# A change to a kernel

A Trainium2 kernel in Tile. Each change is traced through the code before it is run; then its result is given, and at the end why.

## The inputs

From the reference program:

~~~python
D_MODEL = 1024
BATCH = 1
SEQ = 1024
DEPTH = 1
GRID_W = 64
CTX_LEN = 256
A_HEADS = 4
A_DK = 128
A_DV = 128
A_KW = A_HEADS * A_DK
A_VW = A_HEADS * A_DV
A_CHUNK = 16
B_WIDTH = 1024
B_HEADDIM = 64
B_HEADS = B_WIDTH // B_HEADDIM
B_GROUPS = 4
B_HPG = B_HEADS // B_GROUPS
B_STATE = 128
B_CONV = 5
B_CONV_CH = B_WIDTH + 2 * B_GROUPS * B_STATE
B_CHUNK = 128
IN_SIZES = (A_KW, A_KW, A_KW, A_VW, A_VW, B_WIDTH, B_CONV_CH, B_HEADS, B_HEADS, D_MODEL, D_MODEL)
IN_COLS = sum(IN_SIZES)
IN_SPLITS = tuple(int(s) for s in np.cumsum(IN_SIZES)[:-1])
DN_ALPHA = (2 * DEPTH) ** 0.25
DN_BETA = (8 * DEPTH) ** -0.25
LN_EPS = 1e-5
RMS_EPS = 1e-6
F_FLOOR = 1e-30
kernel_name = "hybrid_hgrn2_ssd_prefix_dit"
_first_inputs = setup_inputs
_narrow_inputs = setup_inputs
~~~

The reference program's inputs, by name, type and shape:

~~~text
x: float32 [1, 1024, 1024]
c: float32 [1, 1024]
ctx: float32 [1, 256, 1024]
c_ctx: float32 [1024]
w_mod: float32 [1, 1024, 3072]
b_mod: float32 [1, 3072]
w_in: float32 [1, 1024, 7712]
a_lb_logits: float32 [2, 1, 512]
a_norm_w: float32 [1, 128]
b_conv_w: float32 [1, 5, 2048]
b_conv_b: float32 [1, 2048]
b_dt_bias: float32 [1, 2, 16]
b_a_log: float32 [1, 2, 16]
b_d: float32 [1, 16]
b_norm_w: float32 [1, 1024]
w_proj_a: float32 [1, 512, 1024]
w_proj_b: float32 [1, 1024, 1024]
w_out: float32 [1, 1024, 1024]
ln_g: float32 [1, 1024]
ln_b: float32 [1, 1024]
~~~

## The kernel

This version passes the check below. Parts that the changes do not touch are left out, as marked.

~~~python
import numpy as np
import concourse.bass as bass
from concourse import mybir
P = 128
D = 1024
KT = D // P
L = 1024
LC = 256
NT = L // P
NTC = LC // P
NTA = NT + NTC
ROW = 64
DN_ALPHA = 2.0 ** 0.25
LN_EPS = 1e-5
RMS_EPS = 1e-6
F_FLOOR = 1e-30
AH = 4
BH = 16
BG = 4
HPG = 4
O_Q, O_FF, O_FB, O_I, O_G, O_Z, O_X, O_DT, O_GA, O_GB = (
    0, 512, 1024, 1536, 2048, 2560, 3584, 5632, 5664, 6688)
LEVELS = (1, 2, 4, 8, 16, 32, 64)
AHEAD = 600
AHEAD = 600
AHEAD = 600
F32 = mybir.dt.float32
F32R = mybir.dt.float32r
U8 = mybir.dt.uint8
AF = mybir.ActivationFunctionType
ALU = mybir.AluOpType
PSUM = bass.MemoryType.PSUM
DRAM = bass.MemoryType.DRAM
C_ID, C_LE, C_GE, C_ONE, C_SEL, C_TOT = 0, 128, 256, 384, 512, 576
def constants():
    r = np.arange(P)
    cols = [np.eye(P), r[:, None] <= r[None, :], r[:, None] >= r[None, :], np.ones((P, P)),
            np.tile(np.eye(NT).reshape(1, -1), (P, 1))]
    x = r[:, None] ^ r[None, :]
    masks = [(x >= h) & (x < 2 * h) for h in LEVELS]
    return (np.concatenate([np.asarray(a, np.float32) for a in cols], axis=1),
            np.concatenate(masks, axis=1).astype(np.float32))
def sub(t, base, dims):
    return bass.AP(t.tensor, t.offset + base, [list(t.ap[0])] + [list(d) for d in dims])
def hybrid(tc, x, c, ctx, c_ctx, w_mod, b_mod, w_in, lb_logits, a_norm_w, conv_w, conv_b, dt_bias,
           a_log, b_d, b_norm_w, w_pa, w_pb, w_o, ln_g, ln_b, consts, masks, out):
    from contextlib import ExitStack
    nc = tc.nc
    V, S, T, G = nc.vector, nc.scalar, nc.tensor, nc.gpsimd
    x2, ctx2 = x[0], ctx[0]
    w_in3 = w_in[0].rearrange("(k p) c -> p k c", p=P)
# ... lines 52 to 55 left out
    def pool(st, name, bufs=1, **kw):
        return st.enter_context(tc.tile_pool(name=name, bufs=bufs, **kw))
    with root:
        cp = pool(root, "const")
        wp = pool(root, "wstream", 2)
# ... lines 61 to 63 left out
        def pj(name):
            return ps.tile([P, 512], F32, tag="pj", bufs=3, name=name)
        def sc(name):
            return ps.tile([P, 512], F32, tag="sc", bufs=5, name=name)
        def h4(name, dtype=F32, shape=(P, L)):
            return hp.tile(list(shape), dtype, tag="h4", bufs=20, name=name)
        def ahead(n=AHEAD):
            return tc.high_priority(offset=n)
        cst = cp.tile([P, C_TOT], F32, name="cst")
        nc.sync.dma_start(cst, consts)
        ident = cst[:, C_ID:C_ID + P]
        m_le = cst[:, C_LE:C_LE + P]
        m_ge = cst[:, C_GE:C_GE + P]
        ones = cst[:, C_ONE:C_ONE + P]
        sel = lambda i: cst[:, C_SEL + i * NT:C_SEL + (i + 1) * NT]
        epsr = cp.tile([P, 1], F32, name="epsr")
        V.memset(epsr, RMS_EPS)
        epsl = cp.tile([P, 1], F32, name="epsl")
        V.memset(epsl, LN_EPS)
        ya_d = dp.tile([AH * P, L], F32, name="ya_d")
        yb_d = dp.tile([D, L], F32, name="yb_d")
        ga_d = dp.tile([D, L], F32, name="ga_d")
        gb_d = dp.tile([D, L], F32, name="gb_d")
        cum_d = dp.tile([2, BH, L], F32, name="cum_d")
        ecum_d = dp.tile([2, BH, L], F32, name="ecum_d")
        def split(raw, hi, lo):
            S.copy(hi, raw)
            V.tensor_tensor(lo, raw, hi, ALU.subtract)
        def load_w(src, kn, n, name):
            with ahead():
                raw = wp.tile([P, kn, n], F32, tag="wr", name=name + "r")
                hi = wp.tile([P, kn, n], F32R, tag="wh", name=name + "h")
                lo = wp.tile([P, kn, n], F32R, tag="wl", name=name + "l")
                nc.sync.dma_start(raw, src)
                split(raw, hi, lo)
            return hi, lo
        def mm3(dst, pairs, first=True, last=True):
            n = len(pairs)
            for i, ((ah, al), (bh, bl)) in enumerate(pairs):
                T.matmul(dst, ah, bh, start=(first and i == 0), stop=False)
                T.matmul(dst, al, bh, start=False, stop=False)
                T.matmul(dst, ah, bl, start=False, stop=(last and i == n - 1))
# ... lines 106 to 108 left out
        parts_l = [(0, 512), (512, 512)]
        parts_a = parts_l + [(L, LC)]
        def hsl(k, t0, n):
            if t0 < L:
                return hh[k][:, t0:t0 + n], hl[k][:, t0:t0 + n]
            return hc[k // 4][:, k % 4, :], hc[2 + k // 4][:, k % 4, :]
        def w_col(col, name):
            return load_w(w_in3[:, :, col:col + P], KT, P, name)
        def proj(col, parts, name, w=None):
            hi, lo = w or w_col(col, name)
            for t0, n in parts:
                acc = pj(f"{name}_{t0}")
                mm3(acc[:, :n], [((hi[:, k, :], lo[:, k, :]), hsl(k, t0, n)) for k in range(KT)])
                yield t0, n, acc[:, :n]
        with ExitStack() as st:
            sp = pool(st, "stage")
            nrow = 73
            rows = sp.tile([P, P], F32, name="rows")
# ... lines 127 to 134 left out
            rows2 = sp.tile([P, P], F32, name="rows2")
            S.dma_start(rows2[:80, :], conv_w[0].rearrange("t (b p) -> (t b) p", p=P))
            bd8 = sp.tile([8, 2], F32, name="bd8")
            S.dma_start(bd8, b_d[0].rearrange("(j i) -> j i", i=2))
            bdr = sp.tile([8, 2, 64], F32, name="bdr")
            V.tensor_copy(bdr, bd8[:].unsqueeze(2).broadcast_to([8, 2, 64]))
            wms, xs = {}, {}
            def load_mod(k):
                wms[k] = sp.tile([P, KT, 2, P], F32, tag="wm", bufs=3, name=f"wm{k}")
                for s_ in range(2):
                    nc.sync.dma_start(wms[k][:, :, s_, :], w_mod3[:, :, s_, k * P:(k + 1) * P])
            def load_x(src, i, n):
                for j in range(n):
                    xt = sp.tile([P, D], F32, name=f"xt{i + j}")
                    r = (i + j) % NT
                    nc.sync.dma_start(xt, src[r * P:(r + 1) * P, :])
                    xs[i + j] = xt
            load_mod(0)
            load_x(x2, 0, 4)
            w_ff = w_col(O_FF, "f00")
            load_mod(1)
            w_fb = w_col(O_FB, "f10")
            load_x(x2, 4, 4)
            load_mod(2)
            load_x(ctx2, 8, 2)
            par = cp.tile([P, 176], F32, name="par")
            tp = sc("tp")
            T.transpose(tp[:, :nrow], rows[:nrow, :], ident[:nrow, :nrow])
# ... lines 163 to 172 left out
            cact = cp.tile([P, 16], F32, name="cact")
# ... lines 174 to 177 left out
            modc = cp.tile([P, 2, KT, 2], F32, name="modc")
            for k in range(KT):
# ... lines 180 to 185 left out
                mrow = sp.tile([2, 256], F32, tag="mrow", bufs=2, name=f"mrow{k}")
# ... lines 187 to 192 left out
                for t0, n in parts_a:
# ... lines 194 to 197 left out
                    hm = sp.tile([P, 512], F32, tag="hm", bufs=3, name=f"hm{t0}_{k}")
# ... lines 199 to 206 left out
            sm = sp.tile([P, 8], F32, name="sm")
            mx = sp.tile([P, 8], F32, name="mx")
            lbc = cp.tile([P, 8], F32, name="lbc")
            oml = cp.tile([P, 8], F32, name="oml")
# ... lines 211 to 221 left out
        NQ = 2 * NTA * BH
        DT = tp_.tile([P, 2, NTA, BH], F32, name="DT")
        NCU = tp_.tile([P, 2, NTA, BH], F32, name="NCU")
        WU = tp_.tile([P, 2, NTA, BH], F32, name="WU")
        DEC = tp_.tile([P, 2, NTA, BH], F32, name="DEC")
        gst = ExitStack()
        gp = pool(gst, "gla")
        mk8 = gp.tile([P, len(LEVELS) * P], U8, name="mk8")
        mk = gp.tile([P, L], F32, tag="KX", bufs=2, name="mk")[:, :len(LEVELS) * P]
        nc.sync.dma_start(mk, masks)
        V.tensor_copy(mk8, mk)
        NA = NTA * P
        def gt(tag, bufs, shape, name):
            return gp.tile([P] + list(shape), F32, tag=tag, bufs=bufs, name=name)
        def a_proj(h, pre=None):
            u = {}
            Tt = gt("T", 2, [2, NA], f"T{h}")
            for d, o in ((0, O_FF), (1, O_FB)):
                if pre is None:
                    gen = proj(o + h * P, parts_a, f"f{d}{h}")
                else:
                    gen = [(t0, n, pre[1][d, t0][:, :n]) for t0, n in parts_l]
                    gen += list(proj(0, parts_a[2:], f"f{d}{h}", w=pre[0][d]))
                for t0, n, acc in gen:
                    with ahead():
                        S.activation(Tt[:, d, t0:t0 + n], acc, AF.Sigmoid)
                V.tensor_scalar(Tt[:, d, :], Tt[:, d, :], oml[:, d * 4 + h:d * 4 + h + 1],
                                lbc[:, d * 4 + h:d * 4 + h + 1], ALU.mult, ALU.add)
            u["T"] = Tt
            vt = gt("vt", 2, [NTA, P], f"vt{h}")
            for t0, n, acc in proj(O_I + h * P, parts_a, f"i{h}"):
                with ahead():
                    iT = gt("kt", 3, [512], f"iT{h}_{t0}")
                    S.copy(iT[:, :n], acc)
                tv = sc(f"tv{h}_{t0}")
                for i in range(n // P):
                    T.transpose(tv[:, i * P:(i + 1) * P], iT[:, i * P:(i + 1) * P], ident)
                S.copy(vt[:, t0 // P:(t0 + n) // P, :], tv[:, :n].rearrange("p (a b) -> p a b", b=P))
            u["v"] = vt
            q = gt("q", 2, [L], f"q{h}")
            for t0, n, acc in proj(O_Q + h * P, parts_l, f"q{h}"):
                with ahead():
                    S.copy(q[:, t0:t0 + n], acc)
            u["q"] = q
            return u
        def a_gate(h):
            gs = gt("ky", 2, [L], f"gs{h}")
            for t0, n, acc in proj(O_G + h * P, parts_l, f"g{h}"):
                with ahead():
                    S.activation(gs[:, t0:t0 + n], acc, AF.Silu)
            return gs
        def a_scan(h, u):
            Tt, vt, q = u["T"], u["v"], u["q"]
            K = gt("K", 1, [2, NA], f"K{h}")
            S.activation(K, Tt, AF.Identity, scale=-1.0, bias=1.0)
            V.tensor_scalar(Tt, Tt, F_FLOOR, None, ALU.max)
            Q = gt("Q", 1, [2, L], f"Q{h}")
            for d in range(2):
                V.tensor_tensor(Q[:, d, :], q, Tt[:, 1 - d, :L], ALU.mult)
            kk = gt("ky", 2, [L], f"kk{h}")
            V.tensor_tensor(kk, K[:, 0, :L], K[:, 1, :L], ALU.add)
            PT = gt("PT", 1, [L], f"PT{h}")
            for b in range(2):
                pd = sc(f"pd{h}_{b}")
                for i in range(4):
                    t = (b * 4 + i) * P
                    T.matmul(pd[:, i * P:(i + 1) * P], kk[:, t:t + P], q[:, t:t + P], start=True, stop=True)
                S.copy(PT[:, b * 512:(b + 1) * 512], pd)
            Ka, Qa, Ta = K[:], Q[:], Tt[:]
            for li, lv in enumerate(LEVELS):
                w = 2 * lv
                KX = gt("KX", 2, [L], f"KX{h}_{lv}")
# ... lines 294 to 307 left out
                V.tensor_tensor(qv, qv, sub(Ta, NA + lv, [[w, L // w], [-NA - lv, 2], [0, lv]]), ALU.mult)
                ta = sub(Ta, 0, [[NA, 2], [w, NA // w]])
                V.tensor_tensor(ta, ta, sub(Ta, lv, [[NA, 2], [w, NA // w]]), ALU.mult)
            Sa = gt("S", 1, [2, NT, P], f"S{h}")
            S0 = gt("S0", 1, [2, P], f"S0{h}")
            for d, order in ((0, (8, 9, 0, 1, 2, 3, 4, 5, 6)), (1, (9, 8, 7, 6, 5, 4, 3, 2, 1))):
                prev = None
                for b0 in range(0, 9, 4):
# ... lines 316 to 318 left out
                        T.transpose(tk[:, j * P:(j + 1) * P], K[:, d, i * P:(i + 1) * P], ident)
                    kt = gt("kt", 3, [512], f"kt{h}_{d}_{b0}")
                    S.copy(kt[:, :len(tiles) * P], tk[:, :len(tiles) * P])
                    ub = sc(f"ub{h}_{d}_{b0}")
                    for j, i in enumerate(tiles):
                        T.matmul(ub[:, j * P:(j + 1) * P], kt[:, j * P:(j + 1) * P], vt[:, i, :], start=True, stop=True)
                    for j, i in enumerate(tiles):
# ... lines 326 to 332 left out
                            nxt = Sa[:, d, dst, :]
                            V.scalar_tensor_tensor(nxt, prev, Tt[:, d, i * P:i * P + 1], uj, ALU.mult, ALU.add)
                        prev = nxt
            return PT, Sa, Q
        def rms_rows(ss, n, alloc, name):
            rs = cp.tile([NT, P], F32, tag="rs", bufs=1, name=f"rs_{name}")
            S.activation(rs, ss[:NT, :P], AF.Sqrt, scale=1.0 / n, bias=epsr[:NT, :])
            V.reciprocal(rs, rs)
            rd = dp.tile([NT, P], F32, name=f"rd_{name}")
            nc.sync.dma_start(rd, rs)
            rb = alloc(f"rb_{name}")
            nc.sync.dma_start(rb, bass.AP(rd.tensor, rd[:].offset, [[0, P], [1, L]]))
            return rb
        def a_out(h, u, PT, Sa, Q, gs):
            vt = u["v"]
            ss = sc(f"ss{h}")
            for b in range(2):
                po = sc(f"po{h}_{b}")
                for i in range(4):
                    t = b * 4 + i
                    o = po[:, i * P:(i + 1) * P]
                    T.matmul(o, vt[:, t, :], PT[:, t * P:(t + 1) * P], start=True, stop=False)
                    T.matmul(o, Sa[:, 0, t, :], Q[:, 1, t * P:(t + 1) * P], start=False, stop=False)
                    T.matmul(o, Sa[:, 1, t, :], Q[:, 0, t * P:(t + 1) * P], start=False, stop=True)
                osq = gt("kt", 3, [512], f"osq{h}_{b}")
                S.activation(osq, po, AF.Square)
                V.tensor_tensor(gs[:, b * 512:(b + 1) * 512], po, gs[:, b * 512:(b + 1) * 512], ALU.mult)
                for i in range(4):
                    t = b * 4 + i
                    T.matmul(ss[:NT, :P], sel(t), osq[:, i * P:(i + 1) * P], start=(t == 0), stop=(t == NT - 1))
            rb = rms_rows(ss, P, lambda n: gt("ky", 2, [L], n), f"a{h}")
            V.scalar_tensor_tensor(gs, gs, na_col, rb, ALU.mult, ALU.mult)
            nc.sync.dma_start(ya_d[h * P:(h + 1) * P, :], gs)
        def gate_proj(o, dst, b, alloc, name):
            for t0, n, acc in proj(o + b * P, parts_l, f"{name}{b}"):
                with ahead():
                    g = alloc(f"{name}{b}_{t0}")
                    S.activation(g, acc, AF.Sigmoid)
                    nc.sync.dma_start(dst[b * P:(b + 1) * P, t0:t0 + n], g)
        def time_steps():
            wd_r = wp.tile([P, KT, 32], F32, tag="wr", name="wd_r")
            nc.sync.dma_start(wd_r, w_in3[:, :, O_DT:O_DT + 32])
            wd = wp.tile([P, KT, 2, 32], F32R, tag="wh", name="wd")
            S.copy(wd[:, :, 0, :], wd_r)
            V.tensor_tensor(wd[:, :, 1, :], wd_r, wd[:, :, 0, :], ALU.subtract)
            dtp = gt("K", 1, [2, NA], "dtp")[:64, 0, :]
            for t0, n in parts_a:
                acc = pj(f"dt{t0}")
# ... lines 381 to 383 left out
                    T.matmul(acc[:64, :n], a, hi, start=(k == 0), stop=False)
                    T.matmul(acc[:64, :n], a, lo, start=False, stop=(k == KT - 1))
                S.copy(dtp[:, t0:t0 + n], acc[:64, :n])
            w1, w2 = gt("ky", 2, [L], "dtw1"), gt("ky", 2, [L], "dtw2")
            w3, w4 = gt("KX", 2, [L], "dtw3"), gt("KX", 2, [L], "dtw4")
            q4 = lambda a: a.rearrange("p (a b c) -> p a b c", a=2, b=NTA)
            dtf, e, sr = (w1[:, i * NQ:(i + 1) * NQ] for i in range(3))
# ... lines 391 to 398 left out
            for i in range(NTA):
                dst = ta[:, i * 64:(i + 1) * 64] if i < NT else tb[:, (i - NT) * 64:(i - NT + 1) * 64]
                T.transpose(dst, dtp[:, i * P:(i + 1) * P], ident[:64, :64])
            dtx = q4(dtf)
            for bank, i0, n in ((ta, 0, NT), (tb, NT, NTC)):
                half = lambda o: sub(bank[:], o, [[16, 2], [64, n], [1, BH]])
                S.copy(dtx[:, :, i0:i0 + n, :], half(0))
# ... lines 406 to 418 left out
            fl = lambda t: t[:].rearrange("p a b c -> p (a b c)")
            V.scalar_tensor_tensor(fl(DT), dtf, 0.0, ac, ALU.max, ALU.add)
            V.tensor_tensor(q4(daf), DT, bcast(an), ALU.mult)
            cu, to = sc("cu"), sc("to")
            N1 = NTA * BH
            T.matmul(cu[:, :N1], m_le, daf[:, :N1], start=True, stop=True)
            T.matmul(cu[:, N1:2 * N1], m_ge, daf[:, N1:], start=True, stop=True)
# ... lines 426 to 429 left out
            V.tensor_tensor(fl(WU), to[:, :NQ], CUf, ALU.subtract)
            S.activation(fl(WU), fl(WU), AF.Exp)
            V.tensor_tensor(fl(WU), fl(WU), fl(DT), ALU.mult)
            crow, erow = gt("Q", 1, [2, L], "crow")[:BH], gt("S", 1, [2, L], "erow")[:BH]
            for d in range(2):
                for b in range(2):
                    tr = sc(f"cr{d}{b}")
# ... lines 437 to 439 left out
                    S.activation(erow[:, d, b * 512:(b + 1) * 512], tr[:BH, :], AF.Exp)
            nc.sync.dma_start(cum_d[:].rearrange("d h t -> h d t"), crow)
            nc.sync.dma_start(ecum_d[:].rearrange("d h t -> h d t"), erow)
        u = a_proj(0, ((w_ff, w_fb), accs))
        time_steps()
        for h in range(AH):
            r = a_scan(h, u)
            gs = a_gate(h)
            a_out(h, u, *r, gs)
            if h + 1 < AH:
                u = a_proj(h + 1)
        for b in range(KT):
            gate_proj(O_GA, ga_d, b, lambda n: gt("kt", 3, [512], n), "ga")
        gst.close()
        sst = ExitStack()
        bp = pool(sst, "ssd")
        def bt_(tag, bufs, shape, name):
            return bp.tile([P] + list(shape), F32, tag=tag, bufs=bufs, name=name)
        def conv(acc, n, dst, blk, row, name):
            with ahead():
                raw = bt_("raw", 3, [512], f"rw{name}")
                S.copy(raw[:, :n], acc)
                S.activation(dst, acc, AF.Identity, scale=cw_col(2, blk), bias=cb_col(blk))
            d3 = dst.rearrange("p (a b) -> p a b", b=row)
            r3 = raw[:, :n].rearrange("p (a b) -> p a b", b=row)
            for t, o in ((0, -2), (1, -1), (3, 1), (4, 2)):
                a, z = max(0, -o), row - max(0, o)
                V.scalar_tensor_tensor(d3[:, :, a:z], r3[:, :, a + o:z + o], cw_col(t, blk), d3[:, :, a:z],
                                       ALU.mult, ALU.add)
            S.activation(dst, dst, AF.Silu)
        def b_proj(g):
            xc = bt_("xc", 2, [2, L], f"xc{g}")
            xcc = bt_("xcc", 1, [2, LC], f"xcc{g}")
            for j in range(2):
                blk = 2 * g + j
                for t0, n, acc in proj(O_X + blk * P, parts_a, f"x{blk}"):
                    dst = xc[:, j, t0:t0 + n] if t0 < L else xcc[:, j, :]
                    conv(acc, n, dst, blk, ROW if t0 < L else LC, f"x{blk}_{t0}")
            Bc = bt_("bc", 3, [L], f"B{g}")
            Bcc = bt_("bcc", 1, [LC], f"Bc{g}")
            for t0, n, acc in proj(O_X + D + g * P, parts_a, f"B{g}"):
                dst = Bc[:, t0:t0 + n] if t0 < L else Bcc[:]
                conv(acc, n, dst, 8 + g, ROW if t0 < L else LC, f"B{g}_{t0}")
            Cc = bt_("bc", 3, [L], f"C{g}")
            for t0, n, acc in proj(O_X + D + 512 + g * P, parts_l, f"C{g}"):
                conv(acc, n, Cc[:, t0:t0 + n], 12 + g, ROW, f"C{g}_{t0}")
            return dict(xc=xc, xcc=xcc, B=Bc, Bc=Bcc, C=Cc)
        def b_scan(g, u):
            xc, Bc, Cc = u["xc"], u["B"], u["C"]
            xt = bt_("xt", 1, [NT, 2 * P], f"xt{g}")
# ... lines 490 to 494 left out
                        src = xc[:, j, (i0 + i) * P:(i0 + i + 1) * P] if i0 < NT else u["xcc"][:, j, i * P:(i + 1) * P]
                        T.transpose(tx[:, i * 256 + j * P:i * 256 + (j + 1) * P], src, ident)
                S.copy(xt[:, i0:i0 + 2, :] if i0 < NT else xtc, tx[:].rearrange("p (a b) -> p a b", a=2))
            bt = bt_("ez", 4, [NT, P], f"bt{g}")
            btc = bt_("AM", 4, [NTC, P], f"btc{g}")
            for i0, n in ((8, 2), (0, 4), (4, 4)):
                tx = sc(f"bb{g}_{i0}")
                for i in range(n):
                    src = Bc[:, (i0 + i) * P:(i0 + i + 1) * P] if i0 < NT else u["Bc"][:, i * P:(i + 1) * P]
                    T.transpose(tx[:, i * P:(i + 1) * P], src, ident)
                S.copy(bt[:, i0:i0 + n, :] if i0 < NT else btc, tx[:, :n * P].rearrange("p (a b) -> p a b", a=n))
            x_tok = lambda i: xt[:, i, :] if i < NT else xtc[:, i - NT, :]
            b_tok = lambda i: bt[:, i, :] if i < NT else btc[:, i - NT, :]
            y = xc
            for j in range(2):
# ... lines 510 to 517 left out
                for dst, m in ((CBu, m_le), (CBl, m_ge)):
                    V.tensor_tensor(dst[:, b * 512:(b + 1) * 512].rearrange("p (a b) -> p a b", b=P), c3,
                                    m.unsqueeze(1).broadcast_to([P, 4, P]), ALU.mult)
            orders = ((8, 9, 0, 1, 2, 3, 4, 5, 6, 7), (9, 8, 7, 6, 5, 4, 3, 2, 1, 0))
            prev = [None, None]
            ed = [None, None]
            for pos in range(NTA):
                for d in range(2):
                    i = orders[d][pos]
                    if i < NT:
                        b = i // 4
                        if pos == 2 or pos == 6:
                            ed[d] = bt_("ez", 4, [2, 512], f"e{g}_{d}_{b}")
                            for j in range(2):
                                h0 = HPG * g + 2 * j
                                src = ecum_d[d, h0, b * 512:b * 512 + 512]
# ... lines 534 to 550 left out
                                    ALU.mult)
                    ub = sc(f"bu{g}_{d}_{i}")
                    T.matmul(ub[:, :256], b_tok(i), xw[:].rearrange("p a b -> p (a b)"), start=True, stop=True)
                    ns = bt_("st", 4, [256], f"st{g}_{d}_{i}")
                    if pos == 0:
                        S.copy(ns, ub[:, :256])
                    else:
                        for hq in range(HPG):
                            V.scalar_tensor_tensor(ns[:, hq * 64:(hq + 1) * 64], prev[d][:, hq * 64:(hq + 1) * 64],
                                                   DEC[:, d, i, HPG * g + hq:HPG * g + hq + 1],
                                                   ub[:, hq * 64:(hq + 1) * 64], ALU.mult, ALU.add)
                    prev[d] = ns
            for j in range(2):
                for b in range(2):
                    yi = sc(f"yi{g}_{j}_{b}")
                    for hd_ in range(2):
# ... lines 567 to 571 left out
                        A, M = bt_("AM", 4, [512], f"A{hd}_{b}"), bt_("AM", 4, [512], f"M{hd}_{b}")
# ... lines 573 to 580 left out
                                                   ALU.mult, ALU.add)
                        S.activation(A, A, AF.Exp)
                        V.tensor_tensor(M, M, A, ALU.mult)
                        for i in range(4):
                            t = b * 4 + i
                            T.matmul(yi[hd_ * 64:(hd_ + 1) * 64, i * P:(i + 1) * P], xt[:, t, hq * 64:(hq + 1) * 64],
                                     M[:, i * P:(i + 1) * P], start=True, stop=True)
                    ysl = y[:, j, b * 512:(b + 1) * 512]
                    V.tensor_tensor(ysl, ysl, yi, ALU.add)
            return y
        yb = {}
        def b_out(g, y):
            ss = sc(f"bss{g}")
            for j in range(2):
                blk = 2 * g + j
                zs = bt_("ez", 4, [L], f"z{blk}")
                for t0, n, acc in proj(O_Z + blk * P, parts_l, f"z{blk}"):
                    with ahead():
                        S.activation(zs[:, t0:t0 + n], acc, AF.Silu)
                V.tensor_tensor(y[:, j, :], y[:, j, :], zs, ALU.mult)
                for b in range(2):
                    sq = bt_("AM", 4, [512], f"sq{blk}_{b}")
                    S.activation(sq, y[:, j, b * 512:(b + 1) * 512], AF.Square)
                    for i in range(4):
                        t = b * 4 + i
                        T.matmul(ss[:NT, :P], sel(t), sq[:, i * P:(i + 1) * P], start=(j == 0 and t == 0),
                                 stop=(j == 1 and t == NT - 1))
            rb = rms_rows(ss, 2 * P, lambda n: bt_("ez", 4, [L], n), f"b{g}")
            for j in range(2):
                blk = 2 * g + j
                V.scalar_tensor_tensor(y[:, j, :], y[:, j, :], nb_col(blk), rb, ALU.mult, ALU.mult)
                if g + 1 < BG:
                    nc.sync.dma_start(yb_d[blk * P:(blk + 1) * P, :], y[:, j, :])
                else:
                    yb[blk] = (h4(f"ybh{blk}", F32R), h4(f"ybl{blk}", F32R))
                    split(y[:, j, :], *yb[blk])
        gb_alloc = lambda n: bt_("raw", 3, [512], n)
        gates = list(range(KT))
        u = b_proj(0)
        for g in range(BG):
            y = b_scan(g, u)
            b_out(g, y)
            if g + 1 < BG:
                u = b_proj(g + 1)
                gate_proj(O_GB, gb_d, gates.pop(0), gb_alloc, "gb")
        for b in gates:
            gate_proj(O_GB, gb_d, b, gb_alloc, "gb")
        pa3 = w_pa[0].rearrange("(k p) c -> p k c", p=P)
        pb3 = w_pb[0].rearrange("(k p) c -> p k c", p=P)
        def load_y(src, k, hi, lo, raw, name):
            nc.sync.dma_start(raw, src[k * P:(k + 1) * P, :])
            split(raw, hi, lo)
            return hi, lo
# ... lines 634 to 647 left out
        with ExitStack() as st:
            fp = pool(st, "fin")
            def f4(name, dtype=F32, shape=(P, L)):
                return fp.tile(list(shape), dtype, tag="f4", bufs=24, name=name)
# ... lines 652 to 683 left out
            for nh in range(2):
                cs = slice(nh * 512, (nh + 1) * 512)
                wo = []
                for k in range(KT):
                    with ahead():
                        wr = wp.tile([P, 512], F32, tag="wr", name=f"wor{nh}_{k}")
# ... lines 690 to 693 left out
                for t in range(NT):
# ... lines 695 to 698 left out
                    if nh == 0:
                        rr.append(f4(f"r{t}"))
                        nc.sync.dma_start(rr[t], x2[ts, :])
                        st_.append(cp.tile([P, 2, 6], F32, name=f"bs{t}"))
                    r, bs = rr[t], st_[t]
                    go = wp.tile([P, 512], F32, tag="wh", name=f"go{nh}_{t}")
# ... lines 705 to 709 left out
                    mv = cp.tile([P, 4], F32, tag="mv", bufs=2, name=f"mv{t}")
# ... lines 711 to 716 left out
_INS = ['x', 'c', 'ctx', 'c_ctx', 'w_mod', 'b_mod', 'w_in', 'a_lb_logits', 'a_norm_w', 'b_conv_w', 'b_conv_b',
        'b_dt_bias', 'b_a_log', 'b_d', 'b_norm_w', 'w_proj_a', 'w_proj_b', 'w_out', 'ln_g', 'ln_b']
def kernel(**inputs):
# ... lines 720 to 724 left out
    for name, a in [(n, inputs[n]) for n in _INS] + list(zip(("consts", "masks"), constants())):
        a = np.ascontiguousarray(a)
        arrays[f"in_{name}_dram"] = a
        args.append(nc.dram_tensor(f"in_{name}_dram", a.shape, mybir.dt.from_np(a.dtype), kind="ExternalInput").ap())
    o = nc.dram_tensor("out_0_dram", (1, L, D), F32, kind="ExternalOutput").ap()
# ... lines 730 to 734 left out
~~~

## The check

Each version is built for the chip and then run in the instruction-level simulator with its race detector on. The run must end, and the outputs must be finite and agree with the reference within bounds. A version can fail by a data race, a semaphore race, a deadlock, NaN or inf, wrong values, a read of memory that it has not written, or a refusal by the build. The simulator fills memory that was never written with NaN and refuses most reads of bytes that still belong to an earlier tile. Tile gives a tile its slot at its first write; tiles of one tag take their slots in the order in which the code first writes them, while other ready work may be reordered; a deadlock over slots is found when the kernel is built. The race detector takes semaphore waits and drains, with what follows from them, as order. Queue order serves between TensorE's matmuls and transposes, except in the row-tile case below; on another engine it does not order a compute instruction's write after an earlier compute instruction's read, whatever the distance. It also counts as data races, when nothing orders them, two engines on one PSUM bank and 32-partition quadrant, reads included; two matmuls from different row tiles of one tiling mode into one bank and quadrant; and two Pool instructions in which different Q7 cores both read or both write the same 16 partitions, the cores being counted from each operand's start partition. A wait on an engine's compute instruction covers its earlier compute instructions. Most reads of SBUF or PSUM bytes last written under another tensor's name are refused, padding included.

## Change 1, to the kernel above

~~~diff
--- before.py
+++ after.py
@@ -1,3 +1,5 @@
+from collections import deque
+from itertools import chain
 import numpy as np
 import concourse.bass as bass
 from concourse import mybir
@@ -22,8 +24,9 @@
     0, 512, 1024, 1536, 2048, 2560, 3584, 5632, 5664, 6688)
 LEVELS = (1, 2, 4, 8, 16, 32, 64)
 AHEAD = 600
-AHEAD = 600
-AHEAD = 600
+GRAIN = 512
+FILL_T, FILL_A, FILL_B = 1.0, 1.0, 1.0
+GATES = (1, 1, 1, 5)
 F32 = mybir.dt.float32
 F32R = mybir.dt.float32r
 U8 = mybir.dt.uint8
@@ -42,6 +45,30 @@
             np.concatenate(masks, axis=1).astype(np.float32))
 def sub(t, base, dims):
     return bass.AP(t.tensor, t.offset + base, [list(t.ap[0])] + [list(d) for d in dims])
+class Fill:
+    def __init__(self):
+        self.q = deque()
+    def add(self, gen, name):
+        self.q.append((name, gen))
+    def step(self):
+        while self.q:
+            try:
+                return next(self.q[0][1])
+            except StopIteration:
+                self.q.popleft()
+        return None
+    def until(self, name):
+        while any(n == name for n, _ in self.q):
+            self.step()
+    def window(self, scan, rate):
+        due = 0.0
+        for w in scan:
+            due += w * rate
+            while due > 0:
+                done = self.step()
+                if done is None:
+                    break
+                due -= done
 def hybrid(tc, x, c, ctx, c_ctx, w_mod, b_mod, w_in, lb_logits, a_norm_w, conv_w, conv_b, dt_bias,
            a_log, b_d, b_norm_w, w_pa, w_pb, w_o, ln_g, ln_b, consts, masks, out):
     from contextlib import ExitStack
@@ -70,7 +97,8 @@
         def ahead(n=AHEAD):
             return tc.high_priority(offset=n)
         cst = cp.tile([P, C_TOT], F32, name="cst")
-        nc.sync.dma_start(cst, consts)
+        with tc.high_priority():
+            nc.sync.dma_start(cst, consts)
         ident = cst[:, C_ID:C_ID + P]
         m_le = cst[:, C_LE:C_LE + P]
         m_ge = cst[:, C_GE:C_GE + P]
@@ -149,14 +177,15 @@
                     r = (i + j) % NT
                     nc.sync.dma_start(xt, src[r * P:(r + 1) * P, :])
                     xs[i + j] = xt
-            load_mod(0)
-            load_x(x2, 0, 4)
-            w_ff = w_col(O_FF, "f00")
-            load_mod(1)
-            w_fb = w_col(O_FB, "f10")
-            load_x(x2, 4, 4)
-            load_mod(2)
-            load_x(ctx2, 8, 2)
+            with tc.high_priority():
+                load_mod(0)
+                load_x(x2, 0, 4)
+                w_ff = w_col(O_FF, "f00")
+                load_mod(1)
+                w_fb = w_col(O_FB, "f10")
+                load_x(x2, 4, 4)
+                load_mod(2)
+                load_x(ctx2, 8, 2)
             par = cp.tile([P, 176], F32, name="par")
             tp = sc("tp")
             T.transpose(tp[:, :nrow], rows[:nrow, :], ident[:nrow, :nrow])
@@ -233,18 +262,18 @@
         NA = NTA * P
         def gt(tag, bufs, shape, name):
             return gp.tile([P] + list(shape), F32, tag=tag, bufs=bufs, name=name)
-        def a_proj(h, pre=None):
-            u = {}
+        def a_proj(h, u, pre=None):
             Tt = gt("T", 2, [2, NA], f"T{h}")
             for d, o in ((0, O_FF), (1, O_FB)):
                 if pre is None:
                     gen = proj(o + h * P, parts_a, f"f{d}{h}")
                 else:
                     gen = [(t0, n, pre[1][d, t0][:, :n]) for t0, n in parts_l]
-                    gen += list(proj(0, parts_a[2:], f"f{d}{h}", w=pre[0][d]))
+                    gen = chain(gen, proj(0, parts_a[2:], f"f{d}{h}", w=pre[0][d]))
                 for t0, n, acc in gen:
                     with ahead():
                         S.activation(Tt[:, d, t0:t0 + n], acc, AF.Sigmoid)
+                    yield n / GRAIN
                 V.tensor_scalar(Tt[:, d, :], Tt[:, d, :], oml[:, d * 4 + h:d * 4 + h + 1],
                                 lbc[:, d * 4 + h:d * 4 + h + 1], ALU.mult, ALU.add)
             u["T"] = Tt
@@ -257,19 +286,21 @@
                 for i in range(n // P):
                     T.transpose(tv[:, i * P:(i + 1) * P], iT[:, i * P:(i + 1) * P], ident)
                 S.copy(vt[:, t0 // P:(t0 + n) // P, :], tv[:, :n].rearrange("p (a b) -> p a b", b=P))
+                yield n / GRAIN
             u["v"] = vt
             q = gt("q", 2, [L], f"q{h}")
             for t0, n, acc in proj(O_Q + h * P, parts_l, f"q{h}"):
                 with ahead():
                     S.copy(q[:, t0:t0 + n], acc)
+                yield n / GRAIN
             u["q"] = q
-            return u
-        def a_gate(h):
-            gs = gt("ky", 2, [L], f"gs{h}")
+        def a_gate(h, u):
             for t0, n, acc in proj(O_G + h * P, parts_l, f"g{h}"):
                 with ahead():
-                    S.activation(gs[:, t0:t0 + n], acc, AF.Silu)
-            return gs
+                    if t0 == 0:
+                        u["gs"] = gt("ky", 2, [L], f"gs{h}")
+                    S.activation(u["gs"][:, t0:t0 + n], acc, AF.Silu)
+                yield n / GRAIN
         def a_scan(h, u):
             Tt, vt, q = u["T"], u["v"], u["q"]
             K = gt("K", 1, [2, NA], f"K{h}")
@@ -280,6 +311,7 @@
                 V.tensor_tensor(Q[:, d, :], q, Tt[:, 1 - d, :L], ALU.mult)
             kk = gt("ky", 2, [L], f"kk{h}")
             V.tensor_tensor(kk, K[:, 0, :L], K[:, 1, :L], ALU.add)
+            yield 1.0
             PT = gt("PT", 1, [L], f"PT{h}")
             for b in range(2):
                 pd = sc(f"pd{h}_{b}")
@@ -287,6 +319,7 @@
                     t = (b * 4 + i) * P
                     T.matmul(pd[:, i * P:(i + 1) * P], kk[:, t:t + P], q[:, t:t + P], start=True, stop=True)
                 S.copy(PT[:, b * 512:(b + 1) * 512], pd)
+            yield 1.0
             Ka, Qa, Ta = K[:], Q[:], Tt[:]
             for li, lv in enumerate(LEVELS):
                 w = 2 * lv
@@ -308,6 +341,7 @@
                 V.tensor_tensor(qv, qv, sub(Ta, NA + lv, [[w, L // w], [-NA - lv, 2], [0, lv]]), ALU.mult)
                 ta = sub(Ta, 0, [[NA, 2], [w, NA // w]])
                 V.tensor_tensor(ta, ta, sub(Ta, lv, [[NA, 2], [w, NA // w]]), ALU.mult)
+                yield 1.0
             Sa = gt("S", 1, [2, NT, P], f"S{h}")
             S0 = gt("S0", 1, [2, P], f"S0{h}")
             for d, order in ((0, (8, 9, 0, 1, 2, 3, 4, 5, 6)), (1, (9, 8, 7, 6, 5, 4, 3, 2, 1))):
@@ -319,6 +353,7 @@
                         T.transpose(tk[:, j * P:(j + 1) * P], K[:, d, i * P:(i + 1) * P], ident)
                     kt = gt("kt", 3, [512], f"kt{h}_{d}_{b0}")
                     S.copy(kt[:, :len(tiles) * P], tk[:, :len(tiles) * P])
+                    yield 0.3
                     ub = sc(f"ub{h}_{d}_{b0}")
                     for j, i in enumerate(tiles):
                         T.matmul(ub[:, j * P:(j + 1) * P], kt[:, j * P:(j + 1) * P], vt[:, i, :], start=True, stop=True)
@@ -333,7 +368,8 @@
                             nxt = Sa[:, d, dst, :]
                             V.scalar_tensor_tensor(nxt, prev, Tt[:, d, i * P:i * P + 1], uj, ALU.mult, ALU.add)
                         prev = nxt
-            return PT, Sa, Q
+                    yield 0.2
+            yield from a_out(h, u, PT, Sa, Q)
         def rms_rows(ss, n, alloc, name):
             rs = cp.tile([NT, P], F32, tag="rs", bufs=1, name=f"rs_{name}")
             S.activation(rs, ss[:NT, :P], AF.Sqrt, scale=1.0 / n, bias=epsr[:NT, :])
@@ -343,8 +379,9 @@
             rb = alloc(f"rb_{name}")
             nc.sync.dma_start(rb, bass.AP(rd.tensor, rd[:].offset, [[0, P], [1, L]]))
             return rb
-        def a_out(h, u, PT, Sa, Q, gs):
+        def a_out(h, u, PT, Sa, Q):
             vt = u["v"]
+            gs = u["gs"]
             ss = sc(f"ss{h}")
             for b in range(2):
                 po = sc(f"po{h}_{b}")
@@ -357,6 +394,7 @@
                 osq = gt("kt", 3, [512], f"osq{h}_{b}")
                 S.activation(osq, po, AF.Square)
                 V.tensor_tensor(gs[:, b * 512:(b + 1) * 512], po, gs[:, b * 512:(b + 1) * 512], ALU.mult)
+                yield 0.5
                 for i in range(4):
                     t = b * 4 + i
                     T.matmul(ss[:NT, :P], sel(t), osq[:, i * P:(i + 1) * P], start=(t == 0), stop=(t == NT - 1))
@@ -369,6 +407,7 @@
                     g = alloc(f"{name}{b}_{t0}")
                     S.activation(g, acc, AF.Sigmoid)
                     nc.sync.dma_start(dst[b * P:(b + 1) * P, t0:t0 + n], g)
+                yield n / GRAIN
         def time_steps():
             wd_r = wp.tile([P, KT, 32], F32, tag="wr", name="wd_r")
             nc.sync.dma_start(wd_r, w_in3[:, :, O_DT:O_DT + 32])
@@ -384,6 +423,7 @@
                     T.matmul(acc[:64, :n], a, hi, start=(k == 0), stop=False)
                     T.matmul(acc[:64, :n], a, lo, start=False, stop=(k == KT - 1))
                 S.copy(dtp[:, t0:t0 + n], acc[:64, :n])
+                yield 0.0
             w1, w2 = gt("ky", 2, [L], "dtw1"), gt("ky", 2, [L], "dtw2")
             w3, w4 = gt("KX", 2, [L], "dtw3"), gt("KX", 2, [L], "dtw4")
             q4 = lambda a: a.rearrange("p (a b c) -> p a b c", a=2, b=NTA)
@@ -399,6 +439,7 @@
             for i in range(NTA):
                 dst = ta[:, i * 64:(i + 1) * 64] if i < NT else tb[:, (i - NT) * 64:(i - NT + 1) * 64]
                 T.transpose(dst, dtp[:, i * P:(i + 1) * P], ident[:64, :64])
+            yield 1.0
             dtx = q4(dtf)
             for bank, i0, n in ((ta, 0, NT), (tb, NT, NTC)):
                 half = lambda o: sub(bank[:], o, [[16, 2], [64, n], [1, BH]])
@@ -419,6 +460,7 @@
             fl = lambda t: t[:].rearrange("p a b c -> p (a b c)")
             V.scalar_tensor_tensor(fl(DT), dtf, 0.0, ac, ALU.max, ALU.add)
             V.tensor_tensor(q4(daf), DT, bcast(an), ALU.mult)
+            yield 3.0
             cu, to = sc("cu"), sc("to")
             N1 = NTA * BH
             T.matmul(cu[:, :N1], m_le, daf[:, :N1], start=True, stop=True)
@@ -430,6 +472,7 @@
             V.tensor_tensor(fl(WU), to[:, :NQ], CUf, ALU.subtract)
             S.activation(fl(WU), fl(WU), AF.Exp)
             V.tensor_tensor(fl(WU), fl(WU), fl(DT), ALU.mult)
+            yield 1.0
             crow, erow = gt("Q", 1, [2, L], "crow")[:BH], gt("S", 1, [2, L], "erow")[:BH]
             for d in range(2):
                 for b in range(2):
@@ -440,16 +483,21 @@
                     S.activation(erow[:, d, b * 512:(b + 1) * 512], tr[:BH, :], AF.Exp)
             nc.sync.dma_start(cum_d[:].rearrange("d h t -> h d t"), crow)
             nc.sync.dma_start(ecum_d[:].rearrange("d h t -> h d t"), erow)
-        u = a_proj(0, ((w_ff, w_fb), accs))
-        time_steps()
+        fill = Fill()
+        ua = [{} for _ in range(AH)]
+        fill.add(a_proj(0, ua[0], ((w_ff, w_fb), accs)), "a0")
+        fill.window(time_steps(), FILL_T)
+        fill.until("a0")
         for h in range(AH):
-            r = a_scan(h, u)
-            gs = a_gate(h)
-            a_out(h, u, *r, gs)
+            fill.add(a_gate(h, ua[h]), f"g{h}")
             if h + 1 < AH:
-                u = a_proj(h + 1)
-        for b in range(KT):
-            gate_proj(O_GA, ga_d, b, lambda n: gt("kt", 3, [512], n), "ga")
+                fill.add(a_proj(h + 1, ua[h + 1]), f"a{h + 1}")
+            else:
+                for b in range(KT):
+                    fill.add(gate_proj(O_GA, ga_d, b, lambda n: gt("kt", 3, [512], n), "ga"), "ga")
+            fill.window(a_scan(h, ua[h]), FILL_A)
+            fill.until(f"a{h + 1}")
+        fill.until("ga")
         gst.close()
         sst = ExitStack()
         bp = pool(sst, "ssd")
@@ -467,7 +515,7 @@
                 V.scalar_tensor_tensor(d3[:, :, a:z], r3[:, :, a + o:z + o], cw_col(t, blk), d3[:, :, a:z],
                                        ALU.mult, ALU.add)
             S.activation(dst, dst, AF.Silu)
-        def b_proj(g):
+        def b_proj(g, u):
             xc = bt_("xc", 2, [2, L], f"xc{g}")
             xcc = bt_("xcc", 1, [2, LC], f"xcc{g}")
             for j in range(2):
@@ -475,15 +523,18 @@
                 for t0, n, acc in proj(O_X + blk * P, parts_a, f"x{blk}"):
                     dst = xc[:, j, t0:t0 + n] if t0 < L else xcc[:, j, :]
                     conv(acc, n, dst, blk, ROW if t0 < L else LC, f"x{blk}_{t0}")
+                    yield n / GRAIN
             Bc = bt_("bc", 3, [L], f"B{g}")
             Bcc = bt_("bcc", 1, [LC], f"Bc{g}")
             for t0, n, acc in proj(O_X + D + g * P, parts_a, f"B{g}"):
                 dst = Bc[:, t0:t0 + n] if t0 < L else Bcc[:]
                 conv(acc, n, dst, 8 + g, ROW if t0 < L else LC, f"B{g}_{t0}")
+                yield n / GRAIN
             Cc = bt_("bc", 3, [L], f"C{g}")
             for t0, n, acc in proj(O_X + D + 512 + g * P, parts_l, f"C{g}"):
                 conv(acc, n, Cc[:, t0:t0 + n], 12 + g, ROW, f"C{g}_{t0}")
-            return dict(xc=xc, xcc=xcc, B=Bc, Bc=Bcc, C=Cc)
+                yield n / GRAIN
+            u.update(xc=xc, xcc=xcc, B=Bc, Bc=Bcc, C=Cc)
         def b_scan(g, u):
             xc, Bc, Cc = u["xc"], u["B"], u["C"]
             xt = bt_("xt", 1, [NT, 2 * P], f"xt{g}")
@@ -503,6 +554,7 @@
                     src = Bc[:, (i0 + i) * P:(i0 + i + 1) * P] if i0 < NT else u["Bc"][:, i * P:(i + 1) * P]
                     T.transpose(tx[:, i * P:(i + 1) * P], src, ident)
                 S.copy(bt[:, i0:i0 + n, :] if i0 < NT else btc, tx[:, :n * P].rearrange("p (a b) -> p a b", a=n))
+            yield 0.5
             x_tok = lambda i: xt[:, i, :] if i < NT else xtc[:, i - NT, :]
             b_tok = lambda i: bt[:, i, :] if i < NT else btc[:, i - NT, :]
             y = xc
@@ -518,6 +570,7 @@
                 for dst, m in ((CBu, m_le), (CBl, m_ge)):
                     V.tensor_tensor(dst[:, b * 512:(b + 1) * 512].rearrange("p (a b) -> p a b", b=P), c3,
                                     m.unsqueeze(1).broadcast_to([P, 4, P]), ALU.mult)
+            yield 0.5
             orders = ((8, 9, 0, 1, 2, 3, 4, 5, 6, 7), (9, 8, 7, 6, 5, 4, 3, 2, 1, 0))
             prev = [None, None]
             ed = [None, None]
@@ -560,6 +613,7 @@
                                                    DEC[:, d, i, HPG * g + hq:HPG * g + hq + 1],
                                                    ub[:, hq * 64:(hq + 1) * 64], ALU.mult, ALU.add)
                     prev[d] = ns
+                    yield 0.3
             for j in range(2):
                 for b in range(2):
                     yi = sc(f"yi{g}_{j}_{b}")
@@ -581,26 +635,36 @@
                                                    ALU.mult, ALU.add)
                         S.activation(A, A, AF.Exp)
                         V.tensor_tensor(M, M, A, ALU.mult)
+                        yield 0.6
                         for i in range(4):
                             t = b * 4 + i
                             T.matmul(yi[hd_ * 64:(hd_ + 1) * 64, i * P:(i + 1) * P], xt[:, t, hq * 64:(hq + 1) * 64],
                                      M[:, i * P:(i + 1) * P], start=True, stop=True)
                     ysl = y[:, j, b * 512:(b + 1) * 512]
                     V.tensor_tensor(ysl, ysl, yi, ALU.add)
-            return y
+            yield from b_out(g, y, u)
         yb = {}
-        def b_out(g, y):
+        def z_proj(g, u):
+            for j in range(2):
+                blk = 2 * g + j
+                zs = None
+                for t0, n, acc in proj(O_Z + blk * P, parts_l, f"z{blk}"):
+                    with ahead():
+                        if zs is None:
+                            zs = u[f"z{j}"] = bt_("ez", 4, [L], f"z{blk}")
+                        S.activation(zs[:, t0:t0 + n], acc, AF.Silu)
+                    yield n / GRAIN
+        def b_out(g, y, u):
+            fill.until(f"z{g}")
             ss = sc(f"bss{g}")
             for j in range(2):
                 blk = 2 * g + j
-                zs = bt_("ez", 4, [L], f"z{blk}")
-                for t0, n, acc in proj(O_Z + blk * P, parts_l, f"z{blk}"):
-                    with ahead():
-                        S.activation(zs[:, t0:t0 + n], acc, AF.Silu)
+                zs = u[f"z{j}"]
                 V.tensor_tensor(y[:, j, :], y[:, j, :], zs, ALU.mult)
                 for b in range(2):
                     sq = bt_("AM", 4, [512], f"sq{blk}_{b}")
                     S.activation(sq, y[:, j, b * 512:(b + 1) * 512], AF.Square)
+                    yield 0.2
                     for i in range(4):
                         t = b * 4 + i
                         T.matmul(ss[:NT, :P], sel(t), sq[:, i * P:(i + 1) * P], start=(j == 0 and t == 0),
@@ -615,16 +679,20 @@
                     yb[blk] = (h4(f"ybh{blk}", F32R), h4(f"ybl{blk}", F32R))
                     split(y[:, j, :], *yb[blk])
         gb_alloc = lambda n: bt_("raw", 3, [512], n)
-        gates = list(range(KT))
-        u = b_proj(0)
+        ub_ = [{} for _ in range(BG)]
+        fill.add(b_proj(0, ub_[0]), "b0")
+        fill.until("b0")
+        gate = 0
         for g in range(BG):
-            y = b_scan(g, u)
-            b_out(g, y)
+            fill.add(z_proj(g, ub_[g]), f"z{g}")
             if g + 1 < BG:
-                u = b_proj(g + 1)
-                gate_proj(O_GB, gb_d, gates.pop(0), gb_alloc, "gb")
-        for b in gates:
-            gate_proj(O_GB, gb_d, b, gb_alloc, "gb")
+                fill.add(b_proj(g + 1, ub_[g + 1]), f"b{g + 1}")
+            for _ in range(GATES[g]):
+                fill.add(gate_proj(O_GB, gb_d, gate, gb_alloc, "gb"), "gb")
+                gate += 1
+            fill.window(b_scan(g, ub_[g]), FILL_B)
+            fill.until(f"b{g + 1}")
+        fill.until("gb")
         pa3 = w_pa[0].rearrange("(k p) c -> p k c", p=P)
         pb3 = w_pb[0].rearrange("(k p) c -> p k c", p=P)
         def load_y(src, k, hi, lo, raw, name):
~~~

### Trace

1. The diff hunk by hunk.
 - Imports `deque`, `chain`. Constants `GRAIN`, `FILL_*`, `GATES`; duplicate `AHEAD` lines dropped.
 - Class `Fill`: a Python queue of generators, with `step`, `until`, `window`.
 - `cst` load and the first loads go under `tc.high_priority()`.
 - `a_proj` becomes a generator that fills `u`; for head 0, `list(proj(...))` becomes `chain(gen, proj(...))`. Tags T, vt, kt, q, pj, sc, and the weights in wr/wh/wl.
 - `a_gate` becomes a generator; its `gs` (tag ky, 2 slots) is created at t0 == 0.
 - `a_scan` and `a_out` yield; `a_out` is called from `a_scan`. Tags ky, kt, sc among others.
 - `gate_proj` yields. `time_steps` yields 0.0 in its loop and 1.0, 3.0, 1.0 later; it uses wr, wh, pj, K, ky, KX, sc, Q, S.
 - Driver of the first half: `time_steps` now runs as the scan and `a_proj(0)` as its filler.
 - `b_proj`, `b_scan`, `z_proj`, `b_out` and their driver change likewise: tags xc, xcc, bc, ez, AM, raw, st among others.

2. `Fill` by hand. `window` adds `w * rate` to `due` and steps only `while due > 0`. A yield of 0.0 leaves `due` at 0.0, so no step is taken. `step` returns n/512, that is 1.0 or 0.5, never 0. `until(name)` runs the head of the queue until no entry has that name; for "a4" or "b4" there is none, so it returns at once. The queue logic ends.

3. Order of the code for the first half. `fill.add(a_proj(0, ...))` runs nothing, because a generator body starts at its first `next`. `fill.window(time_steps(), FILL_T)` then runs `time_steps` up to its first positive yield:
 - `wd_r` (tag wr), then `wd = wp.tile([P, KT, 2, 32], F32R, tag="wh", name="wd")`, first written by `S.copy(wd[:, :, 0, :], wd_r)`;
 - the loop over `parts_a`, three trips: `acc = pj(f"dt{t0}")` for t0 = 0, 512, 1024, each followed by `yield 0.0`, so no filler;
 - the transposes, then `yield 1.0`, where the first step of `a_proj(0)` runs.
 Before the change all of `a_proj(0)` stood in front of this.

4. Who holds the wh slots when `wd` is first written? The pool is `pool(root, "wstream", 2)`, and `load_w` and `time_steps` give no `bufs` of their own, so tag wh has 2 slots. `w_ff = w_col(O_FF, "f00")` and `w_fb = w_col(O_FB, "f10")` each take one wh and one wl. Both are passed on as `pre[0]` and read by `proj(0, parts_a[2:], f"f{d}{h}", w=pre[0][d])`, the context part (t0 = 1024, n = 256). So each is live until its context matmuls finish, and `wd` needs one of the two slots.

5. When do the context matmuls come? In the old code, `gen += list(proj(...))` ran them inside `a_proj`, before `time_steps`. Now `chain` defers them. Steps 1 and 2 of `a_proj(0)` yield the two ready `accs` pieces for d = 0; only the third step enters `proj` and makes `acc = pj("f00_1024")`. For d = 1 it is the sixth step. All of these come after the first positive yield, hence after the three `dt` tiles in the code.

6. Is that only code order, which the scheduler may change? The context matmuls have their data: `w_ff`, `hc` and no result of `time_steps`. Lifting them ahead would free a wh slot. But their destination is a tile of tag pj (3 slots), and tiles of one tag are first written in the order in which the code writes them. That order is now dt0, dt512, dt1024, f00_1024, then f10_1024. So f00_1024 may not be first written before dt0.

7. What does the first write of dt0 need? `T.matmul(acc[:64, :n], a, hi, start=(k == 0), stop=False)` writes 64 partitions. The operand `a` comes from the three left-out lines of that loop. Since the output has 64 rows and `out = lhsT.T @ rhs`, `a` has 64 columns, which is `wd`'s 2 × 32; `hi` and `lo` are the n-column moving pair. `wd` has no other printed use, and the dt projection cannot be formed without it. So dt0 needs `wd`.

8. The chain closes:
 - `wd` waits for a wh slot, held by `w_ff` and `w_fb`;
 - `w_ff` is released after the matmuls into f00_1024 and `w_fb` after those into f10_1024;
 - f00_1024 and f10_1024 come after dt0 in tag pj;
 - dt0 is written by matmuls that read `wd`.
 Could a freed pj slot break it? No: the obstacle is the order of the tag, not the number of slots. Could priority break it? `high_priority` surrounds the loads of `w_ff` and `w_fb`, not the context matmuls, and does not change the order of a tag. Could a third wh slot exist? No `bufs` on that tag says so. The cycle stands on every schedule.

9. The `accs` pieces, for comparison. They are read after ta and tb are written in code order, and may hold PSUM slots (their allocation is left out). Their readers are `S.activation(Tt[...], acc, AF.Sigmoid)`, which need only the T slot, so they can be lifted ahead. No cycle follows from them.

10. Tag ky in the heads. `kk` is written before the first yield, `gs` in the first filler step, `rb` in `a_out`. `kk` dies with PT's matmuls, before `rb`. Order kk, gs, rb on two slots moves forward. dtw1 and dtw2 are dead before kk0. Closed.

11. Tag kt across `yield 0.3`. `due` is at most 0 before it, so at most one filler step of at least 0.5 runs, with one `iT` or one gate tile. `kt` plus that one fit in 3 slots. Closed.

12. `u["gs"]` in `a_out`: the gate is at the head of the queue, and the nine yields before the scan's later part far exceed its two steps, so the key exists. `z0` and `z1` are forced by `fill.until(f"z{g}")`.

13. Tag ez (4 slots): bt, two `ed` tiles, z tiles and later `ed` are now interleaved. At pos 0 and 1 of `b_scan` filler may write both z tiles before the four `ed` tiles. bt, z0, z1 hold three, leaving one for the `ed` tiles of both directions, while z is read only in `b_out`, after all of `b_scan`. The second `ed` at pos 2 then needs a slot that bt, the first `ed` or z must free, and both the first `ed` (used again up to pos 5) and bt come free only by later positions. If direction 0's own chain can reach pos 5 without direction 1's `ed`, its `ed` at pos 6 still comes after direction 1's in the tag, so direction 1's can take the freed slot. This is tight and rests partly on left-out lines; it is not needed for the verdict.

14. Forecast. The first fault met is the cycle of steps 4 to 8, between tag wh (2 slots) and the order of tag pj, caused by `chain` putting the context projections behind `time_steps`. It is certain on every schedule that keeps a tag's order, and it is found while the kernel is built, before anything is simulated. Step 13 ranks below it. The forecast is a deadlock over slots.

Verdict before the run: it deadlocks (chance of passing: 4 in 100).

### Result

The version deadlocked.

~~~text
DeadlockException: Deadlock detected!
Tile q0r_950 (needed by I-953, InstDMACopy from kernel.py::125) is waiting for a slot of tag 'wr' of pool 'wstream' (bufs=2); all of that tag's slots are held by i0r_846, wd_r_641.
Tile wd_643 (needed by I-644, InstTensorCopy from kernel.py::415) is waiting for a slot of tag 'wh' of pool 'wstream' (bufs=2); all of that tag's slots are held by f00h_131, f10h_140.
If the tiles on a line above must be live at the same time, raise bufs= for their tag or give some of them another tag.
  line 798, in kernel: with tile.TileContext(nc) as tc:
~~~

## Trying a fix

Steps 4 to 8 found it: `wd_643` lacks a 'wh' slot, held by `f00h_131` and `f10h_140`; `q0r_950` waits behind `wd_r_641`. A repair must write both context projections before `wd`, without extra SBUF. Step 13's 'ez' count, five live, is mended by queueing z last.

~~~diff
--- before.py
+++ after.py
@@ -487,4 +487,6 @@
         ua = [{} for _ in range(AH)]
         fill.add(a_proj(0, ua[0], ((w_ff, w_fb), accs)), "a0")
+        for _ in range(2 * len(parts_a)):
+            fill.step()
         fill.window(time_steps(), FILL_T)
         fill.until("a0")
@@ -685,5 +687,4 @@
         gate = 0
         for g in range(BG):
-            fill.add(z_proj(g, ub_[g]), f"z{g}")
             if g + 1 < BG:
                 fill.add(b_proj(g + 1, ub_[g + 1]), f"b{g + 1}")
@@ -691,4 +692,5 @@
                 fill.add(gate_proj(O_GB, gb_d, gate, gb_alloc, "gb"), "gb")
                 gate += 1
+            fill.add(z_proj(g, ub_[g]), f"z{g}")
             fill.window(b_scan(g, ub_[g]), FILL_B)
             fill.until(f"b{g + 1}")
~~~

Six steps put f00_1024 and f10_1024 before dt0 in 'pj', so both 'wh' slots come free for `wd`. In the scan of B, at least 10 units of filler precede z, while the yields through the position loop add up to at most 7; bt and both `ed` tiles then make three of four 'ez' slots. No pool grows. Left-out users of 'bc', 'AM' or 'sc' remain the main risk. Chance of passing: 80 in 100.

The patched version passed the check.

The patched version passed in the simulator and was not run on a chip. The run confirms the six early steps: with them the build finds no deadlock, so the patch cures the fault. The try's "must write both context projections before `wd`" is too strong: `wd` needs one of the two 'wh' slots, and by the code `f00_1024` alone frees one, so the run does not show that all six steps are needed. The patch gives up the interleaving in the code of those six steps of `a_proj(0)` with `time_steps`. Queueing z last moves its projections behind the position loop; no run tested that hunk alone, so its need is not proven.

## Why change 1 failed

The rule that decides the case is given with the check: tiles of one tag are first written in the order in which the code writes them. A freed slot or a higher priority therefore cannot lift a context projection past the `dt` tiles in tag `pj`. Before the change the plain call of `a_proj(0)` protected these lines: it ran the context projections to their end in front of `time_steps`, so the weights' last readers came before `wd` in the code. The message names the `wh` half of the cycle; the `pj` half follows from the code.

On a chip. The build stops while the instructions are being ordered, so no program exists and nothing reaches a chip.

The trace in hindsight. Steps 4 to 8 decided it, and the message confirms the two holders. The order in step 5 holds, but its reason does not: step 5 and step 14 blame `chain`, while the deferral comes from `a_proj` being a generator whose first step runs after the `dt` tiles are written in the code. With `list` kept inside that generator, both context projections would still stand behind them.

Step 7 inferred the use of `wd` from output rows because the operand lines are left out. Step 9 did not know where `accs` is allocated; in the patched version those pieces are read before `time_steps` in the code, so the question no longer matters.

Step 13 stays open. The yield sums do put both z tiles of the first group (g = 0) before its `ed` tiles in the failing version, but "can reach pos 5 without direction 1's `ed`" rests on left-out lines and passes over tag `st`, where the two directions alternate on 4 slots. In the patched version at least 10 units of filler stand before z, against 7 of yields through the position loop, so the doubt does not arise there.

To carry over. When eager work is turned into a deferred generator, list the slots its inputs keep until it runs, and check whether any code now traced before it needs one of those slots, with no other slot of that tag to come free, and must also go before it, by another tag's write order or by data.
